# A change to a kernel

A Trainium2 kernel in raw Bass. Each change is traced through the code before it is run; then its result is given, and at the end why.

## The inputs

From the reference program:

~~~python
D_MODEL = 1024
BATCH = 1
SEQ = 256
DEPTH = 2
CTX_LEN = 256
GRID_W = 64
RMS_EPS = 1e-6
L2_EPS = 1e-6
ROPE_THETA = 10000.0
Q_BLOCK = 128
HEAD_DIM = 64
ATTN_SCALE = HEAD_DIM ** -0.5
DIFF_HEADS = 4
DIFF_V_DIM = 2 * HEAD_DIM
GQA_Q_HEADS = 8
GQA_KV_HEADS = 2
GQA_REP = GQA_Q_HEADS // GQA_KV_HEADS
DIFF_QK_W = DIFF_HEADS * 2 * HEAD_DIM
DIFF_V_W = DIFF_HEADS * DIFF_V_DIM
GQA_Q_W = GQA_Q_HEADS * HEAD_DIM
GQA_KV_W = GQA_KV_HEADS * HEAD_DIM
ATTN_SPLIT_IDX = (DIFF_QK_W, 2 * DIFF_QK_W, 2 * DIFF_QK_W + DIFF_V_W,
                  2 * DIFF_QK_W + DIFF_V_W + GQA_Q_W,
                  2 * DIFF_QK_W + DIFF_V_W + GQA_Q_W + GQA_KV_W)
ATTN_IN_W = 2 * DIFF_QK_W + DIFF_V_W + GQA_Q_W + 2 * GQA_KV_W
ATTN_OUT_W = DIFF_V_W + GQA_Q_W
GDN_HEADS = 8
GDN_HEAD_DIM = 128
GDN_W = GDN_HEADS * GDN_HEAD_DIM
GDN_CONV_K = 4
GDN_CONV_LEFT = 2
GDN_CHUNK = 64
GDN_IN_W = 4 * GDN_W + 4 * GDN_HEADS
FFN_HIDDEN = -(-8 * D_MODEL // (3 * 256)) * 256
~~~

The reference program's inputs, by name, type and shape:

~~~text
x: float32 [1, 256, 1024]
c: float32 [1, 1024]
ctx: float32 [1, 256, 1024]
c_ctx: float32 [1024]
ada_w: float32 [2, 1024, 6144]
ada_b: float32 [2, 6144]
norm_g: float32 [2, 4, 1024]
attn_w_in: float32 [1, 1024, 2304]
attn_w_out: float32 [1, 1024, 1024]
diff_lambda: float32 [1, 4, 64]
diff_subln_g: float32 [1, 128]
gqa_qk_g: float32 [1, 2, 64]
gdn_w_in: float32 [1, 1024, 4128]
gdn_conv_w: float32 [1, 4, 3072]
gdn_a_log: float32 [1, 2, 8]
gdn_dt_bias: float32 [1, 2, 8]
gdn_norm_g: float32 [1, 128]
gdn_w_out: float32 [1, 1024, 1024]
ffn_w_gate_up: float32 [2, 1024, 5632]
ffn_w_down: float32 [2, 2816, 1024]
~~~

## The kernel

This version passes the check below. Parts that the changes do not touch are left out, as marked.

~~~python
from contextlib import ExitStack
import numpy as np
import concourse.bass as bass
from concourse import mybir
F32 = mybir.dt.float32
F32R = mybir.dt.float32r
BF16 = mybir.dt.bfloat16
ALU = mybir.AluOpType
ACT = mybir.ActivationFunctionType
AXIS_X = mybir.AxisListType.X
P = 128
D = 1024
KT = D // P
CTX, LAT = 256, 256
T = CTX + LAT
STREAMS = ((0, CTX), (CTX, T))
GRID_W = 64
# ... lines 18 to 20 left out
HEAD = 64
# ... lines 22 to 29 left out
GH = 8
GW = GH * P
CHUNK = 128
BLOCK = 32
C_IDENT, C_ONES, C_TRIF, C_TRIB = 0, 128, 256, 384
C_HALF = 512
C_EPS = 514
C_ONE = 515
C_FOLD = 516
C_READ = 518
C_KEEP = 520
C_BLOCK, C_ROT, C_COS, C_SIN = 520, 648, 776, 1032
C_N = 1288
R_NORM, R_C, R_SUB, R_GDN, R_QKG, R_N = 0, 64, 80, 81, 82, 84
def shape_tables():
# ... lines 45 to 55 left out
    rows, cols = (n // GRID_W).astype(np.float32), (n % GRID_W).astype(np.float32)
# ... lines 57 to 71 left out
ADA_TILES = 2
# ... lines 73 to 83 left out
GDN_STEPS = ([("ab", 0)] + [("k", h) for h in range(GH)]
# ... lines 85 to 120 left out
    before = [n // ADA_ROUNDS - 1] if n % ADA_ROUNDS == 0 and n and n - 1 not in flush else []
# ... lines 122 to 124 left out
    for n, (kind, t) in enumerate(QKV_STEPS):
# ... lines 126 to 138 left out
def backbone(nc, x, c, ctx, c_ctx, ada_w, ada_b, norm_g, attn_w_in, attn_w_out, diff_lambda,
             diff_subln_g, gqa_qk_g, gdn_w_in, gdn_conv_w, gdn_a_log, gdn_dt_bias, gdn_norm_g,
             gdn_w_out, ffn_w_gate_up, ffn_w_down, tables, out):
    with ExitStack() as stack:
        def sem(name):
            return stack.enter_context(nc.semaphore(name))
        top = [(nc.sbuf_base + 31) // 32 * 32]
        def at(name, shape, dtype, offset):
            return nc.alloc_sbuf_tensor_at(name, [P] + shape, dtype, offset=offset)[:]
        def place(name, shape, dtype=F32):
# ... lines 149 to 152 left out
        N_RAW, N_SPLIT = 8, 3
        xT = place("xT", [KT, T])
        H_BASE = top[0]
        h_hi = place("h_hi", [KT, T], F32R)
        h_lo = place("h_lo", [KT, T], F32R)
        W_BASE = top[0]
# ... lines 159 to 161 left out
        W_HI_BASE = top[0]
        w_hi = [place(f"w_hi{n}", [KT, P], F32R) for n in range(N_SPLIT)]
        BIG = top[0]
        top[0] += FT * T * 4 * 2
        scr = top[0]
# ... lines 167 to 173 stand in the diff
        silu_c = place("silu_c", [KT, 2])
        mods = place("mods", [2, 6, KT, 2])
        lam_two = place("lam_two", [5])
        gates = place("gates", [13, 4, 2 * GH])
        stats = place("stats", [4, 6])
        sub_gain = place("sub_gain", [1])
        key_sums = place("key_sums", [3, 4, GH])
        block_gates = place("block_gates", [4, BLOCK])
        tab = place("tab", [C_N])
        TAIL = top[0] - (C_N - C_KEEP) * 4
# ... lines 184 to 190 stand in the diff
        tri = [tab[:, C_TRIF:C_TRIF + P], tab[:, C_TRIB:C_TRIB + P]]
        eps, one = tab[:, C_EPS:C_EPS + 1], tab[:, C_ONE:C_ONE + 1]
        tok = at("tok", [4, D], F32, BIG)
        rowsA = at("rowsA", [P], F32, BIG + 16384)
        rowsB = at("rowsB", [P], F32, BIG + 16896)
# ... lines 196 to 209 left out
        v_fm = at("v_fm", [2, T], F32, BIG + 86016)
        s_tmp = at("s_tmp", [2, T], F32, scr)
        a_tmp = at("a_tmp", [2, T], F32, scr + 4096)
        k_fm = at("k_fm", [GH, T], F32, BIG)
        v_tok = at("v_tok", [GH, 4, P], F32, BIG + 16384)
# ... lines 215 to 229 stand in the diff
        z64 = at("z64", [4 * GH, 2 * BLOCK], F32, H_BASE + 16384)
        scan_rhs = at("scan_rhs", [2 * GH, P], F32, H_BASE + 16384)
        v_end = at("v_end", [2 * GH, P], F32, H_BASE + 24576)
        z32 = at("z32", [4 * GH, BLOCK], F32, W_BASE + 4096 * Z_SLOT)
        state = at("state", [2 * GH, P], F32, BIG + 81920)
# ... lines 235 to 255 left out
        products_done = sem("products_done")
        evacuated = [sem(f"evacuated{n}") for n in range(8)]
        raw_in = [sem(f"raw_in{n}") for n in range(N_RAW)]
        w_hi_ready, w_lo_ready = sem("w_hi_ready"), sem("w_lo_ready")
        tables_in, rows_in, tok_in = sem("tables_in"), sem("rows_in"), sem("tok_in")
        act_chain, dve_chain, pool_chain = sem("act_chain"), sem("dve_chain"), sem("pool_chain")
        silu_ready, ada_cleared = sem("silu_ready"), sem("ada_cleared")
        lam_sums, lam_exps, lam_ready = sem("lam_sums"), sem("lam_exps"), sem("lam_ready")
        rows_ready, mods_ready = sem("rows_ready"), sem("mods_ready")
        pre_sq_ready = sem("pre_sq_ready")
        scaled = {(norm, on_vector): sem(f"{norm}_scaled_{'vector' if on_vector else 'gpsimd'}")
                  for norm in ("pre", "post") for on_vector in (False, True)}
        h32_ready, h_ready = sem("h32_ready"), sem("h_ready")
        y_acc_ready, x_updated = sem("y_acc_ready"), sem("x_updated")
        qk_normed, qk_cos, qk_roped, qk_out = sem("qk_normed"), sem("qk_cos"), sem("qk_roped"), sem("qk_out")
        max_ready, probs_ready, o_scaled = sem("max_ready"), sem("probs_ready"), sem("o_scaled")
        o_hi_ready, o_lo_ready = sem("o_hi_ready"), sem("o_lo_ready")
        act_hi_ready, act_lo_ready = sem("act_hi_ready"), sem("act_lo_ready")
        pads_ready = sem("pads_ready")
        conv_done = sem("conv_done")
        gate_pre, gate_exp, gate_sp = sem("gate_pre"), sem("gate_exp"), sem("gate_sp")
# ... lines 277 to 283 stand in the diff
        diagonal_ready, turned_ready = sem("diagonal_ready"), sem("turned_ready")
        blocks_scaled = sem("blocks_scaled")
        cleared = sem("cleared")
        q_decayed, decay_masked, gated = sem("q_decayed"), sem("decay_masked"), sem("gated")
        v_end_ready, state_decayed = sem("v_end_ready"), sem("state_decayed")
        z_ready, q_squared = sem("z_ready"), sem("q_squared")
        read_sq, read32 = sem("read_sq"), sem("read32")
        out_stored = sem("out_stored")
# ... lines 292 to 306 left out
        def wait_raw(eng, key):
            eng.wait_ge(raw_in[where[key] % N_RAW], landed[where[key]])
        def wait_product(eng, job):
            eng.wait_ge(products_done, done_at[job])
        def wait_evacuated(eng, job):
            bank, turn = turn_of[job]
            eng.wait_ge(evacuated[bank], turn)
        def release(ins, job):
            ins.then_inc(evacuated[turn_of[job][0]], 1)
        def bank(job):
            return banks[turn_of[job][0]]
# ... lines 318 to 334 left out
        def scale_pre(eng, i, k, on_vector):
# ... lines 336 to 338 left out
            (nc.vector if on_vector else nc.gpsimd).tensor_tensor(
                h_work[:, k, lo:T], xT[:, k, lo:T], pre_rstd[:, lo:T],
                ALU.mult).then_inc(scaled["pre", on_vector], 1)
        def scale_post(eng, i, k, on_vector):
# ... lines 343 to 345 left out
            (nc.vector if on_vector else nc.gpsimd).tensor_tensor(
                y_views[i][:, k, lo:T], y_views[i][:, k, lo:T], post_views[i][0][:, lo:T],
                ALU.mult).then_inc(scaled["post", on_vector], 1)
# ... lines 349 to 353 left out
        def units(ap):
            return ap.rearrange("p (u n) -> p u n", n=P)
        CHUNKS = T // CHUNK
        LAT_CHUNK = CTX // CHUNK
# ... lines 358 to 369 stand in the diff
        key_sum, key_inv, key_norm = [key_sums[:, n] for n in range(3)]
        sum_b, inv_b = block_gates[:, 0], block_gates[:, 1]
        neg_d2b = [block_gates[:, 2 + d] for d in range(2)]
        def conv_step(n):
            return CONV_TILES.index(GDN_STEPS[n]) if 0 <= n < len(GDN_STEPS) and GDN_STEPS[n] in CONV_TILES else None
# ... lines 375 to 382 left out
        def turned_at(n):
            h = (n - V_LAG - 1 - GH) // 3
            return h if n < LAST and 0 <= h < GH and (n - V_LAG - 1 - GH) % 3 == 0 else None
# ... lines 386 to 401 left out
        def tokens(c):
            return slice(c * CHUNK, (c + 1) * CHUNK)
        def lat_tokens(c):
            return slice((c - LAT_CHUNK) * CHUNK, (c - LAT_CHUNK + 1) * CHUNK)
        def rows(block, count=1):
            return slice(BLOCK * block, BLOCK * (block + count))
        def halves(half):
            return slice(2 * GH * half, 2 * GH * (half + 1))
        def scan_groups(s):
            return [(d, hq) for hq in range(2) for d in range(2)] if s == CHUNKS - 1 else GROUPS
        def scan_jobs(s, d, kinds):
# ... lines 413 to 420 stand in the diff
            jobs += [("T32", 1)]
            jobs += [("KQ", c, hq) for c in range(LAT_CHUNK, CHUNKS) for hq in range(2)]
            jobs += [("Z64", c) for c in range(2)]
            jobs += [("RL", c, 1, hq) for c in range(LAT_CHUNK, CHUNKS) for hq in range(2)]
            jobs += [("T64", 0), ("Z64", 2), ("T64", 1), ("Z64", 3), ("T64", 2), ("T64", 3)]
# ... lines 426 to 432 left out
        def gdn_tensor(pe, take, finish, project, to_tokens):
# ... lines 434 to 455 left out
            for n in range(LAST):
                step(n)
                if n == 1:
                    wait_evacuated(pe, ("gdn", "ab", 0))
# ... lines 460 to 493 left out
            FOUR = [(d, q) for q in range(2) for d in range(2)]
            def off_diagonal(half):
                jobs = [("Z32", d, half, q) for d, q in FOUR]
                dsts = [take(job, "core") for job in jobs]
                for n in range(2 * GH):
# ... lines 499 to 507 stand in the diff
                jobs = [("T32", d, half, q) for d, q in FOUR]
                dsts = [take(job, "core") for job in jobs]
                for n in range(2 * GH):
                    u = 2 * GH * half + n
                    cols = slice(n * BLOCK, (n + 1) * BLOCK)
# ... lines 513 to 537 left out
                            finish(m, (kind, d, c))
            for job in core_jobs():
                kind = job[0]
                if kind == "kt":
                    to_tokens(job, k_fm[:, job[1], :])
# ... lines 543 to 549 stand in the diff
                    pe.wait_ge(turned_in, 2)
                    for d, q in FOUR:
                        wait_evacuated(pe, ("Z32", d, job[1], q))
                    join_32(job[1])
                elif kind == "Z64":
                    pe.wait_ge(diagonal_ready, 2)
# ... lines 556 to 559 left out
                elif kind == "T64":
                    pe.wait_ge(turned_ready, 1)
                    for d in range(2):
                        wait_evacuated(pe, ("Z64", d, job[1]))
# ... lines 564 to 581 left out
                elif kind in ("KS", "VN", "S", "O"):
# ... lines 583 to 588 left out
                    elif kind == "VN":
# ... lines 590 to 592 left out
                        wait_evacuated(pe, ("vt", GH - 1))
                    elif kind == "S":
# ... lines 595 to 598 left out
                        if s == 0:
                            wait_evacuated(pe, ("kt", GH - 1))
                    else:
                        wait_evacuated(pe, ("VN", s, d, hq))
                        pe.wait_ge(q_decayed, 4)
# ... lines 604 to 632 left out
            return k_fm[:, 4 * hq:4 * hq + 4, lat_tokens(scan_chunk(d, s))]
        def o_heads(pair):
            return k_fm[:, 2 * pair:2 * pair + 2, 0:LAT]
        def inverse_back(act, d):
            act.wait_ge(inverse_in, d + 1)
# ... lines 638 to 643 stand in the diff
                if n in (9, 10):
                    hq = n - 9
                    act.wait_ge(conv_done, 4 * hq + 4)
                    part = k_fm[:, 4 * hq:4 * hq + 4, :]
                    nc.scalar.activation(part, part, ACT.Silu).then_inc(k_silu, 1)
                if n < LAST:
                    kind, h = GDN_STEPS[n]
                    key = ("gdn", kind, h)
                    split_to(ahead(key, ("gdn", "z", GH - 1)))
                    wait_product(act, key)
# ... lines 654 to 659 stand in the diff
                        if u >= 2:
                            act.wait_ge(conv_done, u - 1)
                        lo = conv_lo(u)
                        nc.scalar.activation(conv_in[u % 2][:, lo // CTX:2, 2:2 + CTX],
                                             bank(key)[:, lo:T].rearrange("p (s n) -> p s n", n=CTX), ACT.Copy)
                        if kind == "v" and h >= 2:
                            wait_product(act, ("vt", h - 2))
                        release(nc.scalar.activation(conv_dst(u), bank(key)[:, lo:T], ACT.Copy,
                                                     scale=conv_tap(u, CONV_LEFT)), key)
# ... lines 669 to 673 left out
                if n == 1:
# ... lines 675 to 680 left out
                    nc.scalar.activation(gates[:, 2], gates[:, 2], ACT.Ln, bias=one).then_inc(gate_exp, 1)
                if n == 3:
# ... lines 683 to 685 left out
                    nc.scalar.activation(wl, gates[:, 0], ACT.Exp).then_inc(decays_ready, 1)
                for b in E_AT.get(n, []):
                    wait_product(act, ("E",) + b)
                    dst = decay_of(*b)
                    release(nc.scalar.activation(dst, shaped_as(units(bank(("E",) + b)), dst), ACT.Abs), ("E",) + b)
# ... lines 691 to 700 stand in the diff
                        wait_evacuated(act, ("G", c, hq))
# ... lines 702 to 708 stand in the diff
                kind = job[0]
# ... lines 710 to 715 stand in the diff
                    half = job[1]
                    for d, q in [(d, q) for q in range(2) for d in range(2)]:
                        one_bank = ("Z32", d, half, q)
                        part = rows(2 * q + d)
# ... lines 720 to 723 left out
                elif kind == "T32" and job[1] == 0:
                    for d in range(2):
                        act.wait_ge(turned_in, d + 1)
# ... lines 727 to 730 left out
                elif kind == "Z64":
                    c = job[1]
                    for d in range(2):
                        part = slice(64 * d, 64 * d + 64)
                        wait_product(act, ("Z64", d, c))
# ... lines 736 to 738 left out
                elif kind == "RL":
                    c, d, hq = job[1:]
                    wait_product(act, job)
                    ins = nc.scalar.activation(q_dec[d][hq][:, :, lat_tokens(c)], units(bank(job)), ACT.Exp)
                    release(ins, job)
                elif kind == "VN":
                    s, d, hq = job[1:]
                    c = scan_chunk(d, s)
                    if s == 2 and (d, hq) == GROUPS[0]:
                        act.wait_ge(q_decayed, 4)
                        nc.scalar.activation(q_fm, q_fm, ACT.Square, scale=P * RMS_EPS ** 0.5).then_inc(q_squared, 1)
                        nc.scalar.activation(z_fm, z_fm, ACT.Copy, scale=colsA[:, R_GDN:R_GDN + 1]).then_inc(z_ready, 1)
# ... lines 751 to 755 left out
                    if s < CHUNKS - 1:
                        for i in range(4):
                            slot = d * GH + 4 * hq + i
                            last = nc.scalar.activation(v_end[:, slot, :], bank(job)[:, i * P:(i + 1) * P], ACT.Copy,
                                                        scale=unit_gate(end_scale, c, d, 4 * hq + i))
                            if i == 3 and s >= LAT_CHUNK:
                                last.then_inc(v_end_ready, 1)
                    if s >= LAT_CHUNK:
                        for i in range(4):
                            slot = d * GH + 4 * hq + i
                            last = nc.scalar.activation(v_tok[:, 4 * hq + i, d, :], bank(job)[:, i * P:(i + 1) * P], ACT.Copy,
                                                        scale=unit_gate(d2, c, d, 4 * hq + i))
                    release(last, job)
                elif kind == "read":
# ... lines 770 to 772 left out
                    for d in range(2):
                        wait_evacuated(act, ("O", CHUNKS - 1, d, pair // 2))
# ... lines 775 to 778 left out
        def read_scale(act, link, pair):
# ... lines 780 to 783 left out
            link(nc.scalar.activation(read_rstd[:, pair % 2], bank(job), ACT.Ln, bias=tab[:, C_READ:C_READ + 1],
                                      scale=1.0 / P))
            release(nc.scalar.activation(read_rstd[:, pair % 2], read_rstd[:, pair % 2], ACT.Exp, scale=-0.5), job)
        def gdn_vector(dve, link, split_to):
            def gram_banks(n):
                for c, hq in G_AT[n]:
# ... lines 790 to 792 left out
                    for d in range(2):
                        decay = decay_of(c, d, hq)
                        dst = gram[d][:, c * GH + 4 * hq:c * GH + 4 * hq + 4, :]
                        last = nc.vector.tensor_tensor(shaped_as(dst, decay), shaped_as(units(bank(job)), decay), decay,
                                                       ALU.mult)
# ... lines 798 to 820 stand in the diff
                if n < LAST:
                    split_to(ahead(("gdn",) + GDN_STEPS[n], ("gdn", "z", GH - 1)))
                if n == 1:
                    job = ("ab_turned", 0)
# ... lines 825 to 831 left out
                if n == 2:
                    dve.wait_ge(gate_exp, 1)
                    link(nc.vector.tensor_tensor(gates[:, 1], gates[:, 1], gates[:, 2], ALU.add))
                    nc.vector.scalar_tensor_tensor(out=log_decay, in0=gates[:, 1], scalar=-1.0,
                                                   in1=alog_row.unsqueeze(1).to_broadcast([P, CHUNKS, 2 * GH]),
                                                   op0=ALU.mult, op1=ALU.mult).then_inc(gate_sp, 1)
                if n == 3:
                    wait_product(dve, ("cum", 0))
                    ins = nc.vector.tensor_copy(gates[:, 5:7].rearrange("p a c n -> p (a c n)"),
# ... lines 841 to 846 left out
                    nc.vector.tensor_scalar(cum_both[:, :, :, 1, :], spread, -1.0, None, ALU.mult).then_inc(cum_ready, 1)
# ... lines 848 to 853 left out
                if u is not None:
                    kind, h = CONV_TILES[u]
                    wait_evacuated(dve, ("gdn", kind, h))
# ... lines 857 to 859 left out
                    for j in (0, 1, 3):
                        ins = nc.vector.scalar_tensor_tensor(out=dst, in0=src[:, :, j:j + CTX], scalar=conv_tap(u, j),
                                                             in1=dst, op0=ALU.mult, op1=ALU.add)
                        if j < 3:
                            link(ins)
                    ins.then_inc(conv_done, 1)
                if n - 1 in G_AT:
# ... lines 867 to 879 stand in the diff
                    split = lambda ap: ap.rearrange("p c (d h) -> p c d h", d=2)
                    link(nc.vector.tensor_tensor(split(d2), split(beta_g),
# ... lines 882 to 904 stand in the diff
                    for d, q in [(d, q) for q in range(2) for d in range(2)]:
                        one_bank = ("T32", d, half, q)
                        b = 2 * q + d
                        src = bank(one_bank).rearrange("p (u n) -> p u n", n=BLOCK)
# ... lines 909 to 927 left out
                elif kind == "KQ":
                    c, hq = job[1:]
                    dve.wait_ge(decay_masked, 4)
# ... lines 931 to 947 left out
                elif kind == "S":
# ... lines 949 to 951 left out
                    if s == 0:
                        ins = nc.vector.tensor_copy(state[:, slots, :], units(bank(job)))
                    else:
                        dve.wait_ge(state_decayed, decayed_at[s, d, hq])
                        ins = nc.vector.tensor_tensor(state[:, slots, :], units(bank(job)), state[:, slots, :], ALU.add)
                    release(ins, job)
                elif kind == "O":
# ... lines 959 to 961 left out
                    if s == LAT_CHUNK:
                        ins = nc.vector.tensor_copy(dst, units(bank(job)))
                    else:
                        wait_evacuated(dve, ("O", s - 1, 1 - d, hq))
                        ins = nc.vector.tensor_tensor(dst, dst, units(bank(job)), ALU.add)
                    release(ins, job)
                elif kind == "read":
# ... lines 969 to 983 stand in the diff
            wait_evacuated(dve, ("read", pair))
            if pair >= 2:
                dve.wait_ge(o_lo_ready, KT + pair - 1)
            dve.wait_ge(gated, pair + 1)
            nc.vector.tensor_tensor(t, o_heads(pair), read_rstd[:, pair % 2].rearrange("p (h n) -> p h n", h=2),
                                    ALU.mult).then_inc(read32, 1)
            dve.wait_ge(read32, pair + 1)
# ... lines 991 to 1019 stand in the diff
                nc.gpsimd.memset(conv_in[n][:, :, 0:2], 0.0)
                last = nc.gpsimd.memset(conv_in[n][:, :, CTX + 2:CTX + 3], 0.0)
            last.then_inc(pads_ready, 1)
            def clear(big):
                for d in range(2):
                    if big:
                        wait_product(pool, ("Z64", d, CHUNKS - 1))
                        part, cols = (slice(0, 64), slice(64, P)) if d else (slice(64, P), slice(0, 64))
                        last = nc.gpsimd.memset(gram[d][part, :, cols], 0.0)
                        if d == 0:
                            link(last)
                        continue
                    for q in range(2):
                        wait_product(pool, ("Z32", d, 1, q))
                    for q in range(2):
                        a, b = (2 * q, 2 * q + 1) if d else (2 * q + 1, 2 * q)
                        last = nc.gpsimd.memset(gram[d][rows(a), :, rows(b)], 0.0)
                        if q == 0 or d == 0:
                            link(last)
                last.then_inc(cleared, 1)
                pool.wait_ge(cleared, 1 + big)
            def decay_queries(d):
                for hq in range(2):
                    for c in range(LAT_CHUNK, CHUNKS):
                        wait_evacuated(pool, ("RL", c, d, hq))
                    nc.gpsimd.tensor_tensor(q_dec[d][hq], q_dec[d][hq], q_fm[:, 4 * hq:4 * hq + 4, :],
# ... lines 1046 to 1075 stand in the diff
                wait_evacuated(pool, ("S", s - 1, d, hq))
                wait_product(pool, ("O" if s == LAT_CHUNK else "KS", s, d, hq))
                by = el[:, c, slots].unsqueeze(2).to_broadcast([P, 4, P])
                nc.gpsimd.tensor_tensor(state[:, slots, :], state[:, slots, :], by, ALU.mult).then_inc(state_decayed, 1)
            pool.wait_ge(z_ready, 1)
            for pair in range(READS):
                for d in range(2):
                    wait_evacuated(pool, ("O", CHUNKS - 1, d, pair // 2))
                pool.wait_ge(read_sq, pair + 1)
                nc.gpsimd.tensor_tensor(o_heads(pair), o_heads(pair), z_fm[:, 2 * pair:2 * pair + 2, :],
                                        ALU.mult).then_inc(gated, 1)
# ... lines 1087 to 1093 left out
        def _(pe):
            jobs = [0]
            def finish(ins, job):
                jobs[0] += 1
                done_at[job] = jobs[0]
                ins.then_inc(products_done, 1)
# ... lines 1100 to 1147 left out
            def h_waits(i):
                return None if i is None else (lambda k: pe.wait_ge(h_ready, i * KT + k + 1))
# ... lines 1150 to 1177 left out
            def out_project(i, name, base):
                for m in range(KT):
                    if m == 0:
                        pe.wait_ge(o_hi_ready, base)
                        pe.wait_ge(o_lo_ready, base)
# ... lines 1183 to 1246 left out
            def turn(n):
# ... lines 1248 to 1304 left out
        def _(act):
            chain = [0]
            splits = [0]
            def link(ins):
                chain[0] += 1
                ins.then_inc(act_chain, 1)
                act.wait_ge(act_chain, chain[0])
            def split_to(n):
                while splits[0] <= n:
# ... lines 1314 to 1319 left out
                    nc.scalar.activation(w_hi[m % N_SPLIT][:, 0:tiles, 0:w], raw_slot(key)[:, 0:tiles, 0:w],
                                         ACT.Copy).then_inc(w_hi_ready, 1)
# ... lines 1322 to 1431 left out
            for n in range(len(ATT_UNITS) + 4):
# ... lines 1433 to 1444 left out
                if 3 <= n < len(ATT_UNITS) + 3 and ATT_UNITS[n - 3][1] == 3:
# ... lines 1446 to 1455 left out
                    else:
                        tile, half = divmod(head - DIFF_HEADS, 2)
                        rows = slice(half * HEAD, (half + 1) * HEAD)
# ... lines 1459 to 1484 left out
        def _(dve):
            chain = [0]
            splits = [0]
            def link(ins):
                chain[0] += 1
                ins.then_inc(dve_chain, 1)
                dve.wait_ge(dve_chain, chain[0])
# ... lines 1492 to 1501 left out
            def take_mods(group):
# ... lines 1503 to 1511 left out
                if part % 3 and half:
# ... lines 1513 to 1516 left out
                    nc.vector.scalar_tensor_tensor(out=dst, in0=dst, scalar=float(part % 3 == 1), in1=gain,
                                                   op0=ALU.add, op1=ALU.mult).then_inc(mods_ready, 1)
# ... lines 1519 to 1541 left out
            def sum_y(i, m):
# ... lines 1543 to 1547 left out
                else:
                    dve.wait_ge(y_acc_ready, i * KT + m)
                    nc.vector.tensor_tensor(acc, acc, sq, ALU.add).then_inc(y_acc_ready, 1)
# ... lines 1551 to 1589 left out
            nc.vector.tensor_reduce(lam_two[:, 0:2], lam_pairs[:, :, 0, :], AXIS_X, ALU.add).then_inc(lam_sums, 1)
# ... lines 1591 to 1593 left out
            nc.vector.tensor_scalar(sub_gain, colsA[:, R_SUB:R_SUB + 1], 1.0 - LAM_INIT, None,
                                    ALU.mult).then_inc(lam_ready, 1)
# ... lines 1596 to 1601 left out
            for n in range(len(QKV_STEPS) + 2):
# ... lines 1603 to 1618 left out
                for u in stat_at(n):
                    wait_evacuated(dve, ("qk_stat", u))
                    gain = colsA[:, R_QKG + (0 if QK_TILES[u][0] == "gq" else 1):][:, 0:1]
                    nc.vector.scalar_tensor_tensor(out=qk_n[:, u % 3, :], in0=qk_n[:, u % 3, :], scalar=gain,
                                                   in1=qk_sq[:, u % 2, :], op0=ALU.mult,
                                                   op1=ALU.mult).then_inc(qk_normed, 1)
                for u in rotate_at(n):
# ... lines 1626 to 1632 left out
                    nc.vector.tensor_tensor(qk_n[:, u % 3, CTX:T], qk_cosed[:, u % 2, :], qk_sined[:, u % 2, :],
                                            ALU.add).then_inc(qk_roped, 1)
# ... lines 1635 to 1640 left out
            def normalize(n):
# ... lines 1642 to 1655 left out
                nc.vector.scalar_tensor_tensor(out=p[:, 0, :], in0=p[:, 1, :], scalar=stats[:, n % 4, 5:6],
                                               in1=p[:, 0, :], op0=ALU.mult, op1=ALU.add).then_inc(probs_ready, 1)
            def split_o(tile):
                nc.vector.tensor_copy(h_hi[:, tile, :], o_sb[:, tile, :]).then_inc(o_hi_ready, 1)
            for n in range(len(ATT_UNITS) + 4):
# ... lines 1661 to 1673 left out
                if n in SUBLN_AT:
                    h = SUBLN_AT.index(n)
                    wait_evacuated(dve, ("o_stat", h))
                    nc.vector.scalar_tensor_tensor(out=o_sb[:, h, :], in0=o_sb[:, h, :], scalar=sub_gain,
                                                   in1=o_sq, op0=ALU.mult, op1=ALU.mult).then_inc(o_scaled, 1)
# ... lines 1679 to 1703 left out
        def _(pool):
            chain = [0]
            def link(ins):
                chain[0] += 1
                ins.then_inc(pool_chain, 1)
                pool.wait_ge(pool_chain, chain[0])
# ... lines 1710 to 1728 left out
            for n in range(len(QKV_STEPS) + 2):
                for u in rotate_at(n):
# ... lines 1731 to 1736 left out
                    nc.gpsimd.tensor_tensor(qk_cosed[:, u % 2, :], qk_n[:, u % 3, CTX:T], cosT,
                                            ALU.mult).then_inc(qk_cos, 1)
# ... lines 1739 to 1762 left out
        def _(sp):
            def columns(w, lo, width=P):
                return w[:, lo:lo + width].rearrange("(k p) m -> p k m", p=P)
            def source(key):
                kind = key[0]
                if kind == "ada":
                    layer, n = divmod(key[1], ADA_GROUPS * ADA_ROUNDS)
                    group, part = divmod(n, ADA_ROUNDS)
                    rows = slice(part * ADA_TILES * P, (part + 1) * ADA_TILES * P)
# ... lines 1772 to 1788 left out
            sp.dma_start(tab, tables).then_inc(tables_in, 16)
            sp.dma_start(tok[:, 0:2, :], ctx[0].rearrange("(t p) d -> p t d", p=P)).then_inc(tok_in, 16)
            sp.dma_start(tok[:, 2:4, :], x[0].rearrange("(t p) d -> p t d", p=P)).then_inc(tok_in, 16)
            for n, key in enumerate(chunks):
                if n >= N_RAW:
                    last = chunks[n - N_RAW]
                    wait_product(sp, split_job(last))
# ... lines 1796 to 1801 stand in the diff
                        wait_product(sp, ("O", CHUNKS - 1, 1, 1))
                slot, done = w_raw[n % N_RAW], raw_in[n % N_RAW]
                if key[:2] == ("qkv", "gq"):
                    for g in range(GQA_KV):
# ... lines 1806 to 1808 left out
                else:
                    src = source(key)
                    dst = slot.rearrange("p (t a) m -> p t (a m)", t=ADA_TILES) if key[0] == "ada" else slot
                    sp.dma_start(dst[:, 0:src.shape[1], 0:src.shape[2]], src).then_inc(done, 16)
            for t in range(LAT // P):
                for half in range(2):
                    wait_evacuated(sp, ("out", t, half))
# ... lines 1816 to 1822 stand in the diff
SUBLN_AT = [4 * h + 7 for h in range(DIFF_HEADS)]
def split_job(key):
    if key[0] in ("ada", "gate", "down", "qkv", "gdn"):
        return key
# ... lines 1827 to 1845 left out
~~~

## The check

Each version is built for the chip and then run in the instruction-level simulator with its race detector on. The run must end, and the outputs must be finite and agree with the reference within bounds. A version can fail by a data race, a semaphore race, a deadlock, NaN or inf, wrong values, a read of memory that it has not written, or a refusal by the build. The simulator fills memory that was never written with NaN and refuses most reads of bytes that still belong to an earlier tile.

## Change 1, to the kernel above

~~~diff
--- before.py
+++ after.py
@@ -167,7 +167,6 @@
         top[0] += 8448
         colsA = place("colsA", [R_N])
         conv_cols = place("conv_cols", [4 * 3 * GH])
-        OUTER = top[0]
         dt_row = place("dt_row", [2 * GH])
         alog_row = place("alog_row", [2 * GH])
         ada_bias = place("ada_bias", [2 * 6 * KT])
@@ -184,7 +183,7 @@
         ada_rows = place("ada_rows", [ADA_WIDTH])
         lam_row = place("lam_row", [4 * HEAD])
         assert top[0] <= nc.sbuf_usable_end, (top[0], nc.sbuf_usable_end)
-        assert TAIL + 8192 + 2048 + 960 <= nc.sbuf_usable_end, (TAIL, nc.sbuf_usable_end)
+        assert TAIL + 8192 + 2048 <= nc.sbuf_usable_end, (TAIL, nc.sbuf_usable_end)
         ident, ones = tab[:, C_IDENT:C_IDENT + P], tab[:, C_ONES:C_ONES + P]
         block_ones, rotation = tab[:, C_BLOCK:C_BLOCK + P], tab[:, C_ROT:C_ROT + P]
         cosT, sinT = tab[:, C_COS:C_COS + LAT], tab[:, C_SIN:C_SIN + LAT]
@@ -215,15 +214,14 @@
         q_fm = at("q_fm", [GH, LAT], F32, BIG + 32768)
         z_fm = at("z_fm", [GH, LAT], F32, BIG + 40960)
         gram = [at(f"gram{d}", [4 * GH, P], F32, BIG + 49152 + 16384 * d) for d in range(2)]
-        blocks = [at(f"blocks{d}", [BLOCK, BLOCK], F32, BIG + 81920 + 4096 * d) for d in range(2)]
+        blocks = at("blocks", [2, BLOCK, BLOCK], F32, BIG + 81920)
         diagonals = [at(f"diagonals{d}", [4 * GH, BLOCK], F32, BIG + 24576 + 4096 * d) for d in range(2)]
-        inverses = [at("inverses0", [4 * GH, BLOCK], F32, BIG + 28672),
-                    at("inverses1", [4 * GH, BLOCK], F32, H_BASE + 24576)]
+        inverses = [at(f"inverses{d}", [4 * GH, BLOCK], F32, W_BASE + 4096 * (INVERSE_SLOT + d)) for d in range(2)]
         turned_blocks = [at(f"turned_blocks{d}", [4 * GH, BLOCK], F32, W_HI_BASE + 4096 * d) for d in range(2)]
         cum_both = at("cum_both", [4, 4, 2, 2 * GH], F32, BIG + 40960)
         attn3 = at("attn3", [2 * GH, P], F32, TAIL)
         cumT = at("cumT", [T], F32, TAIL + 8192)
-        outer = [at("outer0", [240], F32, TAIL + 8192 + 2048), at("outer1", [240], F32, OUTER)]
+        outer = at("outer", [480], F32, BIG + 47104)
         conv_in = [at(f"conv_in{n}", [2, CTX + 3], F32, scr + 2080 * n) for n in range(2)]
         conv_out = [at(f"conv_out{n}", [T], F32, scr + 4160 + 2048 * n) for n in range(2)]
         k_tok = at("k_tok", [4, GH, P], F32, H_BASE)
@@ -277,7 +275,7 @@
         cum_ready, cum_turned, decays_ready = sem("cum_ready"), sem("cum_turned"), sem("decays_ready")
         decay_ready = sem("decay_ready")
         k_silu, v_silu, q_silu = sem("k_silu"), sem("v_silu"), sem("q_silu")
-        blocks_in, blocks_solved = sem("blocks_in"), sem("blocks_solved")
+        blocks_in, blocks_masked = sem("blocks_in"), sem("blocks_masked")
         steps_done = sem("steps_done")
         key_sums_ready, key_norms, unit_gates = sem("key_sums_ready"), sem("key_norms"), sem("unit_gates")
         diagonals_in, inverse_in, turned_in = sem("diagonals_in"), sem("inverse_in"), sem("turned_in")
@@ -358,12 +356,12 @@
         READS = GH // 2
         CONV_LEFT = 2
         V_LAG = 5
-        INVERSE_AT = 27
+        INVERSE_AT = 30
         LAST = len(GDN_STEPS)
         GROUPS = [(d, hq) for d in range(2) for hq in range(2)]
         E_BANKS = [(c, d, hq) for c in range(CHUNKS) for d, hq in GROUPS]
         E_AT = {4: E_BANKS[0:3], 5: E_BANKS[3:6], 6: E_BANKS[6:9], 7: E_BANKS[9:12], 8: E_BANKS[12:16]}
-        SOLVE_AT = {16 + m: [2 * m + 1, 2 * m + 2] for m in range(15)}
+        SOLVE_AT = {16 + m: [j for j in range(1, BLOCK - 1) if (j - 1) * 14 // 30 == m] for m in range(14)}
         G_AT = {9: [(0, 0), (1, 0)], 10: [(2, 0), (3, 0)], 11: [(0, 1), (1, 1)], 12: [(2, 1), (3, 1)]}
         log_decay, beta_g, cum_g, tot_g, neg_rise = [gates[:, n] for n in (3, 4, 5, 6, 7)]
         el, d2, neg_d2, end_scale, cum_exp, wl = [gates[:, n] for n in (8, 9, 10, 11, 12, 2)]
@@ -413,8 +411,8 @@
             groups = [g for g in scan_groups(s) if d is None or g[0] == d]
             return [(kind, s) + g for kind in kinds for g in groups]
         def core_jobs():
-            jobs = [("inverse", 1), ("kt", 0), ("kt", 1), ("vt", GH - 1), ("kt", 2), ("kt", 3), ("turn", 0)]
-            jobs += [("Z32", half) for half in range(2)] + [("turn", 1)]
+            jobs = [("kt", 0), ("kt", 1), ("vt", GH - 1), ("kt", 2), ("kt", 3), ("turn", 0)]
+            jobs += [("Z32", half) for half in range(2)] + [("turn", 1), ("inverse", 1)]
             jobs += [("kt", h) for h in range(4, GH)]
             jobs += [("T32", 0)]
             jobs += [("RL", c, 0, hq) for c in range(LAT_CHUNK, CHUNKS) for hq in range(2)]
@@ -499,9 +497,8 @@
                     u = 2 * GH * half + n
                     for (d, q), job, dst in zip(FOUR, jobs, dsts):
                         a, b = (2 * q, 2 * q + 1) if d else (2 * q + 1, 2 * q)
-                        right = inverses[1][rows(a), u, :] if d else gram[0][rows(a), u, rows(a)]
                         m = nc.tensor.matmul(dst[rows(b), n * BLOCK:(n + 1) * BLOCK], gram[d][rows(a), u, rows(b)],
-                                             right, start=True, stop=True)
+                                             inverses[d][rows(a), u, :], start=True, stop=True)
                         if n == 2 * GH - 1:
                             finish(m, job)
             def join_32(half):
@@ -543,7 +540,6 @@
                 elif kind == "vt":
                     turn_values(job[1])
                 elif kind == "Z32":
-                    pe.wait_ge(diagonal_ready, 1)
                     pe.wait_ge(inverse_in, 2)
                     off_diagonal(job[1])
                 elif kind == "T32":
@@ -638,6 +634,13 @@
             for b in range(4):
                 last = nc.scalar.activation(gram[d][rows(b), :, rows(b)], inverses[d][rows(b), :, :], ACT.Copy)
             last.then_inc(diagonal_ready, 1)
+        def values_out(act, h):
+            job = ("vt", h)
+            wait_product(act, job)
+            for c in range(CHUNKS):
+                last = nc.scalar.activation(v_tok[:, h, c, :], bank(job)[:, tokens(c)], ACT.Copy,
+                                            scale=key_norm[:, c, h:h + 1])
+            release(last, job)
         def gdn_scalar(act, link, split_to, rstd, preload_logs):
             act.wait_ge(pads_ready, 1)
             for n in range(LAST + 1):
@@ -654,6 +657,8 @@
                     if kind == "ab":
                         release(nc.scalar.activation(conv_out[1][0:4 * GH, :], bank(key)[0:4 * GH, :], ACT.Copy), key)
                     elif kind == "z":
+                        if h == GH - 2:
+                            act.wait_ge(steps_done, 1)
                         release(nc.scalar.activation(z_fm[:, h, :], bank(key)[:, CTX:T], ACT.Silu), key)
                     else:
                         u = CONV_TILES.index((kind, h))
@@ -691,10 +696,6 @@
                 for b in E_AT.get(n, []):
                     wait_evacuated(act, ("E",) + b)
                     nc.scalar.activation(decay_of(*b), decay_of(*b), ACT.Exp, scale=-1.0).then_inc(decay_ready, 1)
-                if n == 14:
-                    act.wait_ge(key_sums_ready, 1)
-                    link(nc.scalar.activation(key_norm, key_sum, ACT.Ln))
-                    nc.scalar.activation(key_norm, key_norm, ACT.Exp, scale=0.5).then_inc(key_norms, 1)
                 if n in (13, 14):
                     d = n - 13
                     for c, hq in G_AT[12]:
@@ -702,7 +703,14 @@
                     for b in range(4):
                         last = nc.scalar.activation(diagonals[d][rows(b), :, :], gram[d][rows(b), :, rows(b)], ACT.Copy)
                     last.then_inc(diagonals_in, 1)
-                if n == INVERSE_AT:
+                if n == 14:
+                    act.wait_ge(key_sums_ready, 1)
+                    link(nc.scalar.activation(key_norm, key_sum, ACT.Ln))
+                    nc.scalar.activation(key_norm, key_norm, ACT.Exp, scale=0.5).then_inc(key_norms, 1)
+                h = turned_at(n - 1)
+                if h is not None:
+                    values_out(act, h)
+                if n == INVERSE_AT + 1:
                     inverse_back(act, 0)
             preload_logs()
             for job in core_jobs():
@@ -710,6 +718,8 @@
                 if kind == "kt":
                     wait_product(act, job)
                     release(nc.scalar.activation(k_tok[:, :, job[1], :], units(bank(job)), ACT.Copy), job)
+                elif kind == "vt":
+                    values_out(act, job[1])
                 elif kind == "inverse":
                     inverse_back(act, 1)
                 elif kind == "Z32":
@@ -798,23 +808,44 @@
                     release(last, job)
             def blocks_out(d):
                 dve.wait_ge(diagonals_in, d + 1)
-                return nc.vector.transpose(blocks[d].rearrange("p i j -> p j i"), diagonals[d].rearrange("p u j -> p j u"))
+                return nc.vector.transpose(blocks[:, d].rearrange("p i j -> p j i"),
+                                           diagonals[d].rearrange("p u j -> p j u"))
             def block_scale(d):
                 link(nc.vector.transpose(neg_d2b[d], beta_g[:, :, d * GH:(d + 1) * GH]))
-                nc.vector.scalar_tensor_tensor(out=neg_d2b[d], in0=neg_d2b[d], scalar=-1.0, in1=inv_b, op0=ALU.mult,
-                                               op1=ALU.mult).then_inc(blocks_in, 1)
+                link(nc.vector.scalar_tensor_tensor(out=neg_d2b[d], in0=neg_d2b[d], scalar=-1.0, in1=inv_b,
+                                                    op0=ALU.mult, op1=ALU.mult))
+                return nc.vector.tensor_tensor(blocks[:, d], blocks[:, d],
+                                               neg_d2b[d].unsqueeze(2 if d else 1).to_broadcast([P, BLOCK, BLOCK]),
+                                               ALU.mult)
+            def solve_step(j):
+                below, known = slice(j + 1, BLOCK), slice(0, j)
+                shape = [P, 2, BLOCK - 1 - j, j]
+                product = outer[:, 0:2 * shape[2] * j].rearrange("p (d i k) -> p d i k", d=2, k=j)
+                link(nc.vector.tensor_tensor(product, blocks[:, :, below, j].unsqueeze(3).to_broadcast(shape),
+                                             blocks[:, :, j, known].unsqueeze(2).to_broadcast(shape), ALU.mult))
+                ins = nc.vector.tensor_tensor(blocks[:, :, below, known], blocks[:, :, below, known], product, ALU.add)
+                if j == BLOCK - 2:
+                    ins.then_inc(steps_done, 1)
+                else:
+                    link(ins)
             def inverse_out(d):
-                dve.wait_ge(blocks_solved, d + 1)
-                if d:
+                dve.wait_ge(steps_done, 1)
+                wait_product(dve, ("gdn",) + GDN_STEPS[LAST - 5 + d])
+                way = "p i j -> p j i" if d else "p j i -> p j i"
+                nc.vector.transpose(inverses[d].rearrange("p u j -> p j u"),
+                                    blocks[:, d].rearrange(way)).then_inc(inverse_in, 1)
+            def turn_scale(d):
+                dve.wait_ge(inverse_in, d + 1)
+                nc.vector.tensor_tensor(blocks[:, d], blocks[:, d],
+                                        neg_d2b[d].unsqueeze(1 if d else 2).to_broadcast([P, BLOCK, BLOCK]),
+                                        ALU.mult).then_inc(blocks_scaled, 1)
+            def turn_out(d):
+                if d == 0:
                     wait_product(dve, ("gdn", "z", GH - 1))
-                nc.vector.transpose(inverses[d].rearrange("p u j -> p j u"),
-                                    blocks[d].rearrange("p i j -> p j i")).then_inc(inverse_in, 1)
-                scaled_cols = neg_d2b[d].unsqueeze(1).to_broadcast([P, BLOCK, BLOCK])
-                dve.wait_ge(inverse_in, d + 1)
-                nc.vector.tensor_tensor(blocks[d], blocks[d], scaled_cols, ALU.mult).then_inc(blocks_scaled, 1)
-            def turn_out(d):
                 dve.wait_ge(blocks_scaled, d + 1)
-                nc.vector.transpose(turned_blocks[d].rearrange("p u i -> p i u"), blocks[d]).then_inc(turned_in, 1)
+                way = "p i j -> p i j" if d else "p j i -> p i j"
+                nc.vector.transpose(turned_blocks[d].rearrange("p u i -> p i u"),
+                                    blocks[:, d].rearrange(way)).then_inc(turned_in, 1)
                 a, half = ((3, 0) if d else (0, 1))
                 nc.vector.memset(turned[rows(a), :, rows(half)], 0.0)
             for n in range(LAST + 1):
@@ -867,13 +898,14 @@
                     gram_banks(n - 1)
                 if n == 14:
                     link(blocks_out(0))
-                    link(nc.vector.tensor_scalar(sum_b, blocks[0].rearrange("p i j -> p (i j)")[:, 0:BLOCK * BLOCK:BLOCK + 1], eps, None, ALU.add))
+                    link(nc.vector.tensor_scalar(sum_b, blocks[:, 0].rearrange("p i j -> p (i j)")[:, 0:BLOCK * BLOCK:BLOCK + 1],
+                                                 eps, None, ALU.add))
                     link(nc.vector.reciprocal(inv_b, sum_b))
-                    block_scale(0)
+                    link(block_scale(0))
                     nc.vector.transpose(key_sum, sum_b).then_inc(key_sums_ready, 1)
                 if n == 15:
                     link(blocks_out(1))
-                    block_scale(1)
+                    block_scale(1).then_inc(blocks_in, 1)
                 if n == 16:
                     dve.wait_ge(key_sums_ready, 1)
                     link(nc.vector.reciprocal(key_inv, key_sum))
@@ -882,23 +914,17 @@
                                                  key_inv.unsqueeze(2).to_broadcast([P, CHUNKS, 2, GH]), ALU.mult))
                     nc.vector.tensor_scalar(neg_d2, d2, -1.0, None, ALU.mult)
                     nc.vector.tensor_tensor(end_scale, d2, wl, ALU.mult).then_inc(unit_gates, 1)
-                h = turned_at(n - 1)
-                if h is not None:
-                    values_out(dve, h)
                 if n == 16:
-                    dve.wait_ge(blocks_in, 2)
-                    solve_begin(nc.vector, link, 1)
-                for m in SOLVE_AT.get(n, []):
-                    solve_step(nc.vector, link, 1, m)
-                if n == INVERSE_AT:
-                    inverse_out(0)
+                    dve.wait_ge(blocks_masked, 1)
+                for j in SOLVE_AT.get(n, []):
+                    solve_step(j)
+                if n in (INVERSE_AT, INVERSE_AT + 1):
+                    inverse_out(n - INVERSE_AT)
+                if n in (INVERSE_AT + 1, INVERSE_AT + 2):
+                    turn_scale(n - INVERSE_AT - 1)
             for job in core_jobs():
                 kind = job[0]
-                if kind == "vt":
-                    values_out(dve, job[1])
-                elif kind == "inverse":
-                    inverse_out(job[1])
-                elif kind == "turn":
+                if kind == "turn":
                     turn_out(job[1])
                 elif kind == "T32":
                     half = job[1]
@@ -969,15 +995,6 @@
                     if job[1] >= 1:
                         read_out(dve, link, job[1] - 1)
             read_out(dve, link, READS - 1)
-        def values_out(dve, h):
-            job = ("vt", h)
-            wait_product(dve, job)
-            if h == 0:
-                dve.wait_ge(key_norms, 1)
-            if h == 6:
-                dve.wait_ge(diagonal_ready, 1)
-            release(nc.vector.tensor_tensor(v_tok[:, h, :, :], units(bank(job)),
-                                            key_norm[:, :, h].unsqueeze(2).to_broadcast([P, CHUNKS, P]), ALU.mult), job)
         def read_out(dve, link, pair):
             heads = slice(2 * pair, 2 * pair + 2)
             t = read_t[:, pair % 2]
@@ -991,29 +1008,6 @@
             nc.vector.tensor_copy(h_hi[:, heads, CTX:T], t).then_inc(o_hi_ready, 1)
         decayed_list = [j[1:] for j in core_jobs() if j[0] == "S" and j[1]]
         decayed_at = {key: n + 1 for n, key in enumerate(decayed_list)}
-        def solve_step(engine, link, d, n):
-            x = blocks[d]
-            j = n if d else BLOCK - 1 - n
-            below = slice(j + 1, BLOCK) if d else slice(0, j)
-            known = slice(0, j) if d else slice(j + 1, BLOCK)
-            shape = [P, below.stop - below.start, known.stop - known.start]
-            product = outer[d][:, 0:shape[1] * shape[2]].rearrange("p (i k) -> p i k", k=shape[2])
-            link(engine.tensor_tensor(product, x[:, below, j].unsqueeze(2).to_broadcast(shape),
-                                      x[:, j, known].unsqueeze(1).to_broadcast(shape), ALU.mult))
-            ins = engine.tensor_tensor(x[:, below, known], x[:, below, known], product, ALU.add)
-            if n == BLOCK - 2:
-                ins.then_inc(steps_done, 1)
-            else:
-                link(ins)
-        def solve_begin(engine, link, d):
-            x = blocks[d]
-            link(engine.tensor_tensor(x, x, neg_d2b[d].unsqueeze(2).to_broadcast([P, BLOCK, BLOCK]), ALU.mult))
-        def solve_end(pool, link, d):
-            way = 1 if d else -1
-            link(nc.gpsimd.affine_select(blocks[d], blocks[d], [[way, BLOCK], [-way, BLOCK]], ALU.is_gt, 0.0, base=0,
-                                         channel_multiplier=0))
-            nc.gpsimd.memset(blocks[d].rearrange("p i j -> p (i j)")[:, 0:BLOCK * BLOCK:BLOCK + 1],
-                             1.0).then_inc(blocks_solved, 1)
         def gdn_gpsimd(pool, link, split_o):
             pool.wait_ge(x_updated, 2 * KT)
             for n in range(2):
@@ -1046,30 +1040,26 @@
                                             ALU.mult).then_inc(q_decayed, 1)
             def mask_decays(c):
                 for d in range(2):
-                    mask = tri[d].unsqueeze(1)
+                    way = -1 if d else 1
                     if c == LAT_CHUNK:
-                        part = xT[:, 4 * d:4 * d + 4, 0:CTX].rearrange("p k (u n) -> p k u n", n=P)
-                        mask = mask.unsqueeze(1).to_broadcast([P, 4, 2, P])
+                        part, repeats = xT[:, 4 * d:4 * d + 4, 0:CTX].rearrange("p k (u n) -> p k u n", n=P), [4, 2]
                     else:
-                        part = attn3[:, d * GH:(d + 1) * GH, :]
-                        mask = mask.to_broadcast([P, GH, P])
-                    nc.gpsimd.tensor_tensor(part, part, mask, ALU.mult).then_inc(decay_masked, 1)
+                        part, repeats = attn3[:, d * GH:(d + 1) * GH, :], [GH]
+                    nc.gpsimd.affine_select(part, part, [[0, n] for n in repeats] + [[way, P]], ALU.is_ge, 0.0, base=0,
+                                            channel_multiplier=-way).then_inc(decay_masked, 1)
+            for c in range(LAT_CHUNK, CHUNKS):
+                for hq in range(2):
+                    wait_evacuated(pool, ("G", c, hq))
+                mask_decays(c)
             pool.wait_ge(blocks_in, 1)
-            solve_begin(nc.gpsimd, link, 0)
-            for n in range(1, BLOCK - 1):
-                solve_step(nc.gpsimd, link, 0, n)
-            pool.wait_ge(steps_done, 1)
-            solve_end(pool, link, 0)
-            for c in range(LAT_CHUNK, CHUNKS):
-                mask_decays(c)
-            pool.wait_ge(steps_done, 2)
-            solve_end(pool, link, 1)
-            pool.wait_ge(blocks_solved, 2)
+            link(nc.gpsimd.affine_select(blocks, blocks, [[0, 2], [1, BLOCK], [-1, BLOCK]], ALU.is_gt, 0.0, base=0,
+                                         channel_multiplier=0))
+            nc.gpsimd.memset(blocks.rearrange("p d i j -> p d (i j)")[:, :, 0:BLOCK * BLOCK:BLOCK + 1],
+                             1.0).then_inc(blocks_masked, 1)
             clear(False)
+            clear(True)
             decay_queries(0)
             decay_queries(1)
-            pool.wait_ge(q_decayed, 4)
-            clear(True)
             for s, d, hq in decayed_list:
                 c = scan_chunk(d, s)
                 slots = slice(d * GH + 4 * hq, d * GH + 4 * hq + 4)
@@ -1796,6 +1786,8 @@
                 if key[0] == "gdnout":
                     if n % N_RAW == Z_SLOT:
                         wait_product(sp, ("T32", 1, 1, 1))
+                    elif n % N_RAW in (INVERSE_SLOT, INVERSE_SLOT + 1):
+                        wait_product(sp, ("Z64", 1, CHUNKS - 1))
                     elif n % N_RAW in (TURNED_SLOT, TURNED_SLOT + 1):
                         wait_product(sp, ("T64", 1, CHUNKS - 1))
                     elif n % N_RAW in (Q_DEC_SLOT, Q_DEC_SLOT + 1):
@@ -1816,7 +1808,7 @@
                 sp.dma_start(out[0, t * P:(t + 1) * P, :], out_sb[:, t, :]).then_inc(out_stored, 16)
             sp.wait_ge(out_stored, 16 * (LAT // P))
 ROW_DMAS = 12
-TURNED_SLOT, Q_DEC_SLOT, Z_SLOT = 0, 5, 7
+TURNED_SLOT, INVERSE_SLOT, Q_DEC_SLOT, Z_SLOT = 0, 2, 5, 7
 LAST_SUB = 3
 LAST_QKV = ("qkv",) + QKV_STEPS[-1]
 SPLIT_OUT_AT = len(ATT_UNITS) - 4
~~~

### Trace

1. Hunks in order.
- `OUTER` and the two old outer buffers go. `outer` becomes 480 floats at BIG+47104.
- `blocks` becomes one [2, 32, 32] buffer at BIG+81920. `inverses` move to raw weight slots 2 and 3.
- Semaphore `blocks_solved` becomes `blocks_masked`. `INVERSE_AT` becomes 30, and `SOLVE_AT` spreads j over n=16..29.
- `("inverse", 1)` moves after `("turn", 1)`. The Z32 right operand becomes `inverses[d]`, and its wait on `diagonal_ready` goes.
- `values_out` moves from vector to scalar. The `key_norm` block moves below the diagonals copy. `z` h=6 waits on `steps_done`.
- The vector engine solves both directions. The new functions are `inverse_out`, `turn_scale` and `turn_out`.
- Pool loses the solve, masks with `affine_select`, and runs `clear(True)` before the queries.
- SP gains a refill wait for slots 2 and 3.

2. Space. `blocks` keeps both old addresses: 81920 and 86016, 4096 bytes each. `outer` takes 1920 bytes, 47104..49024, below `gram` at 49152. The largest product is j=15: 2·16·15 = 480 floats, which fits exactly. Removing 960 bytes from the tail assert matches the removed outer0.

3. Does `outer` collide with `z_fm`? Head h of `z_fm` is at 40960+1024h, so heads 6 and 7 overlap it. Scalar does `act.wait_ge(steps_done, 1)` at h=6. By the visible lag formula (v at 9+3h), if z is the third of each triple, z 6 is step 29. The vector solve also ends at n=29 and needs no evacuation of step 29 for it. `cum_both` ends at 43008, clear of `outer`. Neither a collision nor a cycle appears.

4. Solve loop. `(j-1)*14//30` gives m=0 for j=1,2,3, m=7 for j=16, 17 and 18, and m=13 for j=29,30. Every j from 1 to 30 appears once. Each product and add is linked except j=30, which raises `steps_done`; `inverse_out` waits on that. Operands have three free dimensions and lie in SBUF.

5. Algebra of d=0. The decay is `Abs` followed by `Exp, scale=-1.0`, so it is symmetric and the gram block is too. Solving the lower half of the transpose turns the row scale into a column scale, `unsqueeze(1)` for d=0. `inverse_out` drops the swap for d=0, `turn_scale` uses `unsqueeze(2)`, and `turn_out` swaps. All four agree with a transposed solve. The strict mask is applied before the steps, and row > j > column stays strictly lower. The values are consistent.

6. `inverses` in raw slots. The writer waits for products `GDN_STEPS[LAST - 5 + d]`. If the last gdn chunk sits in slot 6, steps LAST-5 and LAST-4 are in slots 2 and 3; the chunk list is left out. A finished product implies both weight splits were read. The refill waits for `("Z64", 1, CHUNKS - 1)`. PE reaches that only after all Z32 products and `diagonal_ready >= 2`, which covers scalar's reads in `inverse_back`. The refill is closed by those two.

7. Z32 waits `inverse_in >= 2`, raised by the two transposes, and reads `gram` off the diagonal, which `inverse_back` does not write. Moving `("inverse", 1)` later delays only `diagonal_ready` 2, which Z64 awaits. Nothing between it and the move needs it.

8. Pool. `mask_decays` first waits for every `("G", c, hq)` of its chunk, so the vector reads of the decays are done. `blocks_in` rises once, after the linked d=0 scale and the d=1 scale. `clear(True)` waits for Z64 products. PE's path there takes scalar and vector evacuations and the already issued masks; q_decayed is needed only at O. No cycle is visible. The `affine_select` patterns have three free dimensions.

9. `v_tok` against `diagonals`. Each v_tok head is 2048 bytes from 16384, so heads 4,5 cover diagonals0 and 6,7 cover diagonals1. Scalar's `key_sums_ready` wait at n=14 follows vector's linked `blocks_out(0)`. Its `inverse_in` wait at n=31 follows `blocks_out(1)`, before h=6 at n=33. The removed `diagonal_ready` wait protected the old inverses0 and is no longer needed.

10. Removed waits of `values_out`. The old vector function had `if h == 0: dve.wait_ge(key_norms, 1)`. The new scalar function reads `scale=key_norm[:, c, h:h + 1]` after only `wait_product(act, job)`. The writer, also scalar, is `nc.scalar.activation(key_norm, key_norm, ACT.Exp, scale=0.5).then_inc(key_norms, 1)`, with no link. Is the write ordered before the read? Write at n=14; `turned_at(14)` is 0, so the first read is at n=15.

11. Could another wait between them supply the order? The candidates are these.
- Product of gdn step 15: its weights, with three split buffers, were split before the Exp.
- Splits at n=15: they can run ahead only to step 17 and wait at most for product 14.
- `conv_done` waits: they concern tiles two earlier.
- `("vt", 0)`: PE turns it at its own n=14. It needs the v silu, which cannot lie at scalar n=15 after the wait for product 15 if the turn precedes that product, as the loop suggests.
- Scalar's release of bank 15 comes just before the read, and nothing waits for it in return.

Lines 434-455 and 669-673 are left out, so a hidden link is not excluded; none of the printed waits depends on an instruction after the Exp.

12. Does scalar's queue order suffice? The Trainium skill's page "VectorE: DVE Perf Modes" reports that a same-engine read-after-write is not made safe by queue order, and names a ScalarE output used as the next operation's `scale` as read stale. One intervening operation was measured to remove staleness, and there are several here, so the numbers are probably right. The detector asks for a semaphore order, though. The kernel pays for one at such places: `link(... ACT.Ln)` just above, `wait_evacuated(act, ("E",) + b)` before Exp, and `dve.wait_ge(key_sums_ready, 1)` at n=16. This pair has none, and `key_norms` now has no visible waiter.

13. Weighing. Layout, algebra, slots and pool order hold. The one defect is the unordered `key_norm` write and `scale` read on scalar, at n=14 and n=15, met on every schedule. The forecast is a data race, short of certainty because of the left-out lines.

Verdict before the run: it fails with a data race (chance of passing: 27 in 100).

### Result

The version failed with a data race.

~~~text
RaceCondition: Single-core race (core 0)
READ(key_sums_83) without proper synchronization with prior op WRITE(key_sums_83) which is Activation instruction #534, but this READ is only synchronized with Activation instructions through #533.
Prior Instruction I-9479 : ACT Activation wait:S[act_chain]>=16 out=[dt.float32@key_sums_83_set+64:[[96, 128], [1, 32]]] in=[dt.float32@key_sums_83_set+64:[[96, 128], [1, 32]], 0, 0.5, 0] func=ActivationFunctionType.Exp  update:S[key_norms]++1
Current Instruction I-9489 : ACT Activation wait:S[products_done]>=481 out=[dt.float32@v_tok_109_set:[[4096, 128], [1, 128]]] in=[dt.float32@bank5_set:[[512, 128], [1, 128]], 0, dt.float32@key_sums_83_set+64:[[96, 128], [1, 1]], 0] func=ActivationFunctionType.Copy 
~~~

## Trying a fix

Steps 10 to 12 found this fault. I-9479 (#534) is the `Exp` write of `key_norm` in `key_sums_83`; I-9489 is the first `values_out` read, ordered only through #533. The repair restores the `key_norms` wait before head 0's read, which covers the later heads.

~~~diff
--- before.py
+++ after.py
@@ -638,4 +638,6 @@
             job = ("vt", h)
             wait_product(act, job)
+            if h == 0:
+                act.wait_ge(key_norms, 1)
             for c in range(CHUNKS):
                 last = nc.scalar.activation(v_tok[:, h, c, :], bank(job)[:, tokens(c)], ACT.Copy,
~~~

The `Exp` at n=14 raises `key_norms` once, on completion, and precedes the wait at n=15 in the scalar queue, so the wait orders write before read and cannot deadlock. No buffer or count changes. The remaining risk is a fault hidden behind this one, in the raw slots of `inverses`, the earlier `clear(True)` or the `outer` overlap, whose left-out neighbours cannot be read. The printed waits there hold, so a pass is likely. Chance of passing: 82 in 100.

The patched version passed the check.

The run confirms that the restored `key_norms` wait removes the message and that no further fault was hidden in the simulator; the patched version was not run on a chip. The patch cures the fault and undoes no part of the change. It gives up only the freedom of head 0's read to start before the `Exp` completes. Waiting directly after the `Exp` would also do. No printed line shows the same slip elsewhere.

## Why change 1 failed

Off the tensor engine, order on one engine's queue does not make a read after a write safe; a semaphore wait or an explicit drain must cover the writer. That queue order does not suffice here comes from the message and agrees with the skill pages. Before the change, `values_out` ran on the vector engine and `dve.wait_ge(key_norms, 1)` at head 0 protected the read.

On a chip (not run) harm is unclear. The VectorE page measured stale reads when the next operation uses a ScalarE accumulator output as `scale`, and one intervening operation removed staleness on VectorE. Here other activations stand between, so those measurements do not settle this case.

The trace in hindsight. The forecast was right, by the true cause. Steps 10 to 12 decided it.

False:
- Step 1, "The new functions are `inverse_out`, `turn_scale` and `turn_out`": only `turn_scale` is new among these; the diff rewrites `inverse_out` and `turn_out`, which the kernel already had.
- Step 8, "q_decayed is needed only at O": ScalarE's VN branch at `s == 2` also does `act.wait_ge(q_decayed, 4)`.
- Step 8, "The `affine_select` patterns have three free dimensions": the `attn3` one, `[GH]` plus `[way, P]`, has two.
- Step 11, "release of bank 15": only eight banks exist; step 15's product is meant.
- Step 12 is too wide: the page names a ScalarE accumulator output, and the one intervening operation that it reports is a DVE operation.

Steps 3, 6 and 11 leaned on left-out lines. The result settles the doubt about a hidden link. The patched version's pass supports the conclusions of steps 2 to 9 in the simulator, though not the two false sentences of step 8.

To carry over. When a consumer moves onto the engine that also writes an operand it reads, check that a semaphore wait or an explicit drain still orders the read after that write; queue order alone does not cover the read.
